# A change to a kernel

A Trainium2 kernel in Tile for eight cores. Each change is traced through the code before it is run; then its result is given, and at the end why.

## The inputs

From the reference program:

~~~python
D_MODEL = 1024
BATCH = 1
SEQ = 512
DEPTH = 2
N_MIXERS = 2
N_SSD = (DEPTH + 1) // 2
N_GMLP = DEPTH // 2
SSD_EXPAND = 2
SSD_INNER = SSD_EXPAND * D_MODEL
SSD_HEADDIM = 64
SSD_HEADS = SSD_INNER // SSD_HEADDIM
SSD_GROUPS = 8
SSD_STATE = 128
SSD_CONV_DIM = SSD_INNER + 2 * SSD_GROUPS * SSD_STATE
SSD_IN_DIM = 2 * SSD_INNER + 2 * SSD_GROUPS * SSD_STATE + SSD_HEADS
CONV_K = 4
CHUNK = 128
DT_MIN = 0.001
DT_MAX = 0.1
GMLP_INNER = 2 * D_MODEL
GMLP_GROUPS = 16
GMLP_GROUP_DIM = GMLP_INNER // GMLP_GROUPS
GMLP_CHUNK = 128
FFN_DIM = int(math.ceil((8 * D_MODEL / 3) / 256) * 256)
PLE_DIM = 256
RMS_EPS = 1e-6
LN_EPS = 1e-5
kernel_name = 'hybrid_ssd_gmlp_trunk'
_first_inputs = setup_float32
_narrow_inputs = setup_float32
~~~

The reference program's inputs, by name, type and shape, before any split over the cores:

~~~text
x: bfloat16 [1, 512, 1024]
p: bfloat16 [2, 1, 512, 256]
norm_mix: bfloat16 [2, 1024]
norm_ffn: bfloat16 [2, 1024]
ssd_w_in: bfloat16 [1, 1024, 6176]
ssd_conv_w: bfloat16 [1, 4, 4096]
ssd_conv_b: bfloat16 [1, 4096]
ssd_dt_bias: bfloat16 [1, 32]
ssd_a_log: bfloat16 [1, 32]
ssd_d: bfloat16 [1, 32]
ssd_norm_w: bfloat16 [1, 2048]
ssd_w_out: bfloat16 [1, 2048, 1024]
gmlp_w_in: bfloat16 [1, 1024, 4096]
gmlp_b_in: bfloat16 [1, 4096]
gmlp_ln_w: bfloat16 [1, 2048]
gmlp_ln_b: bfloat16 [1, 2048]
gmlp_w_s: bfloat16 [1, 16, 128, 128]
gmlp_b_s: bfloat16 [1, 16, 128]
gmlp_w_out: bfloat16 [1, 2048, 1024]
ffn_w_gate: bfloat16 [2, 1024, 2816]
ffn_w_up: bfloat16 [2, 1024, 2816]
ffn_w_down: bfloat16 [2, 2816, 1024]
ple_w_proj: bfloat16 [2, 256, 1024]
ple_norm: bfloat16 [2, 1024]
ple_gate_norm: bfloat16 [2, 1024]
ple_w_gate: bfloat16 [2, 1024, 1024]
final_norm: bfloat16 [1024]
~~~

## The kernel

This version passes the check below. Parts that the changes do not touch are left out, as marked.

~~~python
from concourse import mybir
import concourse.bass as bass
BF = mybir.dt.bfloat16
HF = mybir.dt.float16
F32 = mybir.dt.float32
ALU = mybir.AluOpType
ACT = mybir.ActivationFunctionType
AX = mybir.AxisListType
G = [list(range(8))]
W8 = ("core_a", "core_b", "hbm")
NP = 4
CP = 4 // NP
N = 128 * CP
NT = 16 * CP
BUFS = {"esq": 1, "ew": 1, "ot": 2, "rws": 1, "sqx": 1, "rwf": 1, "sg": 4, "g": 4, "gss": 4, "xd": 4, "wm": 4, "bt": 4, "xe": 3, "gs": 1, "cbm": 4, "gn": 4}
PART_TILES = ("a2s", "nsq", "nhw", "hns", "nrs", "mid", "hg", "pbase", "prb", "pth", "vv", "bst", "uu", "mv", "lrs", "vn", "gm", "dc")
ROW_TILES = ("esq", "ew", "rws", "rwf", "a2s", "nsq", "nhw", "nrs", "hns", "mid", "sg")
SSD_TILES = ("sqx", "rh", "dtv", "dtn", "cbm", "wm", "xd", "xe", "bt", "sd", "g", "y1", "gs", "gss", "gn")
HOP = {"PE": 0.2, "DVE": 0.13, "ACT": 0.13, "POOL": 0.13}
class Steps:
    def __init__(self):
        self.free = {"PE": 0.3, "DVE": 0.3, "ACT": 0.3, "POOL": 1.3, "DMA": 1.2}
        self.writes, self.live, self.done = {}, [], {}
        self.end, self.cols, self.filler, self.cur = 0.0, {}, None, None
        self.slots, self.held = {"a": [0.0] * 4, "t": [0.0] * 2, "s": [0.0] * 2}, {}
    def pe_rate(self, t):
        k = int((t + 8.6) / 3.4133)
        if self.cols.get(k - 1, 0) < 3060:
            return 1200.0
        return 2400.0 if self.cols.get(k - 2, 0) < 3060 else 1950.0
    def span(self, ap):
        dims = ap.ap
        width = dims[0][0] or 1
        lo = ap.offset % width if isinstance(ap.offset, int) else 0
        return lo, lo + sum((n - 1) * st for st, n in dims[1:]) + 1
    def ready(self, ap):
        lo, hi = self.span(ap)
        w = self.writes.get(ap.name, {})
        if (lo, hi) in w:
            return w[lo, hi]
        return max((t for (a, b), t in w.items() if a < hi and b > lo), default=0.0)
# ... lines 42 to 69 left out
    def alloc(self, tag, name, reads):
        if self.slots[tag]:
            self.slots[tag].remove(min(self.slots[tag]))
        self.held[name] = [tag, reads]
    def move(self, dst, src, nbytes, rate, lat, after=0.0):
        t = max(self.free["DMA"], after)
        if src is not None:
            t = max(t, self.ready(src) + 0.35)
            self.free["POOL"] = max(self.free["POOL"], self.ready(src)) + 0.1
        self.free["DMA"] = t + nbytes / rate
        self.end = max(self.end, self.free["DMA"] + lat)
        self.writes.setdefault(dst.name, {})[self.span(dst)] = self.free["DMA"] + lat
    def add(self, gen, prio, eng="PE", ready=0.0):
        self.live.append([gen, prio, ready, eng, None])
    def spawn(self, gen, eng, prio=0.5):
        self.add(gen, prio, eng, self.end)
    def fire(self, name, at=None):
        self.done[name] = self.end if at is None else at
    def start(self, th):
        t = max(th[2], self.free[th[3] if th[3] in self.free else "PE"])
        if th[3] not in self.free:
            for tag in th[3][2:]:
                t = max(t, min(self.slots[tag], default=1e9))
        return t
# ... lines 94 to 119 left out
    def __init__(self, steps, real, eng):
        self.steps, self.real, self.eng, self.last = steps, real, eng, None
    def __getattr__(self, op):
        f = getattr(self.real, op)
        def call(*a, **k):
            r = f(*a, **k)
            self.last = r
            if op in ("dma_start", "partition_id", "preload_act_table", "preload_act_table_set", "memset", "affine_select"):
                return r
            aps = [x for x in list(a) + [v for n, v in k.items() if n not in ("out", "accum_out")] if hasattr(x, "free_size")]
            outs = [k[n] for n in ("out", "accum_out") if n in k]
            if "out" not in k:
                outs, aps = [aps[0]] + outs, aps[1:]
            self.steps.note(self.eng, op, outs, aps)
            return r
# ... lines 135 to 151 left out
def kernel(tc, ins, outs):
    nc = tc.nc
    E = Steps()
    V, S, P, T = (Engine(E, r, e) for r, e in ((nc.vector, "DVE"), (nc.scalar, "ACT"), (nc.gpsimd, "POOL"), (nc.tensor, "PE")))
    out = outs[0]
    def dep(later, earlier):
        tc.add_manual_dep(
            later.ins,
            earlier.ins.name,
            mybir.DependencyInfo(mybir.DependencyClass.Sync, mybir.DependencyReason.DATA),
            reason="issue order",
        )
    with (
        tc.sbuf_pool(name="const", bufs=1) as cp,
        tc.sbuf_pool(name="common", bufs=3) as common,
        tc.psum_pool(name="ps", bufs=1) as ps,
    ):
        pools = [cp]
        late_cm = []
        tmp_cm = tc.sbuf_pool(name="tmp0", bufs=2)
        tmp0 = tmp_cm.__enter__()
        class wk:
            @staticmethod
            def tile(shape, dt, name):
                return (tmp0 if name in SSD_TILES else common if name in ROW_TILES else late_cm[1]).tile(shape, dt, name=name, bufs=BUFS.get(name, NP if name in PART_TILES else 2))
        early_cm = tc.sbuf_pool(name="early", bufs=1)
        ep = early_cm.__enter__()
        def ct(shape, dt=BF, name=None):
            return pools[-1].tile(shape, dt, name=name)
        def et(shape, dt=BF, name=None):
            return ep.tile(shape, dt, name=name)
        def pt(shape, dt=F32, tag="a", name="pa", reads=1):
            t = ps.tile(shape, dt, tag=tag, name=name, bufs={"a": 4, "t": 2, "s": 2}[tag])
            E.alloc(tag, t[:].name, reads)
            return t
        xr = et([128, 4, 1024], name="xr")
        xin = ins["x"][0].rearrange("(j p) d -> p j d", p=128)
# ... lines 189 to 195 left out
        def D(out, in_):
            r = nc.sync.dma_start(out=out, in_=in_)
            n = out.partition_size() * out.free_size() * 2
            run = in_.ap[-1][1] * 2
            E.move(out, None, n, 335e3 if run >= 512 else 180e3, 0.9, E.free["PE"] if E.live else 0.0)
            return r
# ... lines 202 to 251 left out
        V.memset(mhalf[:], -0.5)
        def rsqrt(dst, src):
            p, n = src.shape
            P.tensor_tensor(dst, src, mhalf[0:p, 0:n], ALU.pow)
        wg, wu, wd, wpg, wpp = [], [], [], [], []
        def load_ffn(l):
            g = ct([128, 8, 352], name=f"wg{l}")
            d1 = nc.sync.dma_start(out=g[:], in_=ins["ffn_w_gate"][l].rearrange("(k p) c -> p k c", p=128))
            u = ct([128, 8, 352], name=f"wu{l}")
            nc.sync.dma_start(out=u[:], in_=ins["ffn_w_up"][l].rearrange("(k p) c -> p k c", p=128))
            d = ct([128, 3, 1024], name=f"wd{l}")
            nc.sync.dma_start(out=d[:, 0:2, :], in_=ins["ffn_w_down"][l][0:256, :].rearrange("(k p) c -> p k c", p=128))
            nc.sync.dma_start(out=d[0:96, 2, :], in_=ins["ffn_w_down"][l][256:352, :])
            wg.append(g), wu.append(u), wd.append(d)
        def load_ple(l):
            pp = ct([128, 2, 1024], name=f"wpp{l}")
            nc.sync.dma_start(out=pp[:], in_=ins["ple_w_proj"][l].rearrange("(k p) c -> p k c", p=128))
            pg = ct([128, 8, 1024], name=f"wpg{l}")
            for q in range(2):
                nc.sync.dma_start(out=pg[:, 4 * q : 4 * q + 4, :], in_=ins["ple_w_gate"][l].rearrange("(k p) c -> p k c", p=128)[:, 4 * q : 4 * q + 4, :])
            wpp.append(pp), wpg.append(pg)
# ... lines 273 to 283 left out
        a2a_d, ag_d, st_d, fin_d = {}, {}, {}, {}
        shared = []
        for q in range(NP):
            for s in range(4):
                if s < 2:
                    a2a_d[s, q] = ct([128, 8, 8 * NT], HF if s == 0 else BF, name=f"a2a{s}_{q}")
                    ag_d[s, q] = ct([128, 8, 8, NT], HF, name=f"ag{s}_{q}")
                    shared += [a2a_d[s, q][:], ag_d[s, q][:]]
                else:
                    a2a_d[s, q], ag_d[s, q] = a2a_d[1, q], ag_d[s - 2, q]
            st_d[q] = ct([128, 8, 6 * CP], F32, name=f"st{q}")
            shared.append(st_d[q][:])
            for j in range(CP):
                fin_d[q, j] = ag_d[0, q][:].rearrange("p r o t -> p (r o t)").bitcast(BF)[:, 1024 * j : 1024 * j + 1024]
        with tc.collective(replica_groups=G, shared_outs=shared, sems=(8 + CP) * NP) as cc:
            sems = list(cc.sems)
            def send(dst, src, **kw):
                sem = sems.pop(0)
                n = dst.partition_size() * dst.free_size() * (4 if str(dst.dtype).endswith("32") else 2)
                E.move(dst, src, n, 360e3, 0.45)
                inc = cc.remote_dma_broadcast_einops(dst, src, remote_sem=sem, **kw)
                cc.wait_inc(sem, inc, acquire=[dst])
            pwm = pt([128, 256], F32, "s", "pss")
            for i in range(13):
                T.matmul(pwm[:], onesf[:], warm[:], start=True, stop=True)
            E.slots[E.held.pop(pwm[:].name)[0]].append(E.free["PE"])
            def start_fillers(tag):
                pw = pt([128, 256], F32, tag, "pss" if tag == "s" else "pt")
                def filler():
                    T.matmul(pw[:], onesf[:], warm[:], start=True, stop=True)
                E.filler = filler
# ... lines 315 to 328 left out
            nfin = vec[:, 56:64]
            def vecs(dst, src):
                n = dst.shape[1]
                pv = pt([128, n], BF, "t", "pt")
                T.transpose(pv[:], src[:], ident[0:n, 0:n])
                S.copy(dst[:], pv[:])
# ... lines 335 to 340 left out
            def x_stats(q):
                for j in (2 * q, 2 * q + 1):
                    sqx = wk.tile([128, 1024], BF, name="sqx")
                    S.activation(sqx[:], xr[:, j, :], ACT.Square, accum_out=ssx[:, j : j + 1])
            def x_half(q, ks):
                for k2 in ks:
                    px = pt([128, 2, 256], BF, "t", "pt", 2)
                    for kk in range(2):
                        k = 2 * k2 + kk
                        for jj in range(2):
                            T.transpose(px[:, kk, 128 * jj : 128 * jj + 128], xr[:, 2 * q + jj, 128 * k : 128 * k + 128], ident[:])
                    for kk in range(2):
                        k = 2 * k2 + kk
                        V.tensor_scalar(hnT[:, k, 256 * q : 256 * q + 256], px[:, kk, :], nmix[0][:, k : k + 1], None, ALU.mult)
            def x_rs(q):
                sl = slice(2 * q, 2 * q + 2)
                V.tensor_scalar(rsx[:, sl], ssx[:, sl], 1.0 / 1024, 1e-6, ALU.mult, ALU.add)
                rsqrt(rsx[:, sl], rsx[:, sl])
            def x_rsb(q):
                pb = pt([128, 256], F32, "s", "pss")
                for jj in range(2):
                    T.matmul(pb[:, 128 * jj : 128 * jj + 128], rsx[:, 2 * q + jj : 2 * q + jj + 1].to_broadcast((128, 128)), identf[:], start=True, stop=True)
                S.copy(rsb[:, 256 * q : 256 * q + 256], pb[:])
# ... lines 364 to 386 left out
            def decay_dt():
# ... lines 388 to 391 left out
                v = wk.tile([128, 4, 4], F32, name="dtv")
                na = wk.tile([128, 4, 4], F32, name="dtn")
# ... lines 394 to 399 left out
            def decay_da(v, na):
                V.scalar_tensor_tensor(dt[:], v[:], 0.0, na[:], ALU.max, ALU.add)
                V.tensor_tensor(dab[:], dt[:], bc4(aneg[:]), ALU.mult)
                pm = pt([128, 4, 12], F32, "s", "pss")
                for j in range(4):
                    for i, mt in enumerate((tri, stri, onesf)):
                        T.matmul(pm[:, j, 4 * i : 4 * i + 4], mt[:], dab[:, j, :], start=True, stop=True)
                S.activation(sm[:], pm[:], ACT.Exp)
            def decay_rh(j):
                rh = wk.tile([128, 4, 128], BF, name="rh")
                V.tensor_tensor(
                    rh[:],
                    tri[:].unsqueeze(1).to_broadcast((128, 4, 128)),
                    dab[:, j, :].unsqueeze(2).to_broadcast((128, 4, 128)),
                    ALU.mult,
                )
                return rh
            def decay_lm(j, rh):
                pl = pt([128, 512], F32, "s", "pss")
                T.matmul(pl[:], stri[:], rh[:], start=True, stop=True)
                S.activation(Lm[:, j, :], pl[:], ACT.Exp)
            def aneg_exp():
                S.activation(aneg[:], hv[:, 1, :], ACT.Exp)
            def aneg_neg():
                V.tensor_scalar(aneg[:], aneg[:], -1.0, None, ALU.mult)
# ... lines 425 to 445 left out
            def in_xbc(q, c):
                t0, N = 256 * q, 256
                w = (wx[:, :, 0:128], wx[:, :, 128:256], wb[:], wc[:])[c]
                pp = pt([128, N])
                for k in range(8):
                    T.matmul(pp[:], w[:, k, :], hnT[:, k, t0 : t0 + N], start=k == 0, stop=k == 7)
                return pp
            def pre_evac(q, c, pp):
                V.tensor_tensor(pre[:, c, 3 + 256 * q : 259 + 256 * q], pp[:], rsb[:, 256 * q : 256 * q + 256], ALU.mult)
# ... lines 455 to 459 left out
                def tail():
                    S.activation(xbc[:, c, t0 : t0 + N], pp[:], ACT.Silu, bias=vec1[:, 16 + c : 17 + c])
                    convs[q] += 1
                    if convs[q] == 4:
                        E.fire(f"conv{q}")
                    return
                    yield
                E.spawn(tail(), "ACT")
            convs = [0, 0]
            def in_z(j):
                pp = pt([128, 256])
                for k in range(8):
                    T.matmul(pp[:], hnT[:, k, 128 * j : 128 * j + 128], wz[:, k, :], start=k == 0, stop=k == 7)
                def tail():
                    S.activation(sz[:, j, :], pp[:], ACT.Silu, scale=rsx[:, j : j + 1])
                    E.fire(f"z{j}")
                    return
                    yield
                E.spawn(tail(), "ACT")
# ... lines 479 to 482 left out
            def state_chain():
                for j in range(3):
# ... lines 485 to 494 left out
                    if j < 2:
                        yield "POOL"
                        sd = wk.tile([128, 256], F32, name="sd")
                        P.tensor_tensor(h4(sd[:]), h4(st[:, j + 1, :]), hb(sm[:, j + 1, 8:12]), ALU.mult)
            def ssd_chunk(j):
                yield ("PEt", f"conv{j // 2}")
                cs = slice(128 * j, 128 * j + 128)
                B, C = xbc[:, 2, cs], xbc[:, 3, cs]
# ... lines 503 to 508 left out
                bts[j] = bt = wk.tile([128, 128], BF, name="bt")
                S.copy(bt[:], ptk[:, 256:384])
                yield ("DVE", 0)
                xd = wk.tile([128, 256], BF, name="xd")
                V.tensor_tensor(h4(xd[:]), h4(ptk[:, 0:256]), hb(dt[:, j, :]), ALU.mult)
                cbm = wk.tile([128, 128], BF, name="cbm")
                V.tensor_tensor(cbm[:], pcb, tri[:], ALU.mult)
                yield ("POOL", 0.45)
                if j < 3:
                    xes[j] = xe = wk.tile([128, 256], BF, name="xe")
# ... lines 519 to 521 left out
                wm = wk.tile([128, 4, 128], BF, name="wm")
# ... lines 523 to 532 left out
                g = wk.tile([128, 256], F32, name="g")
                if j > 0:
                    y1 = wk.tile([128, 256], F32, name="y1")
# ... lines 536 to 541 left out
                gs = wk.tile([128, 256], BF, name="gs")
                ss = wk.tile([128, 1], F32, name="gss")
# ... lines 544 to 549 left out
                gn = wk.tile([128, 256], HF, name="gn")
                V.tensor_scalar(gn[:], g[:], ss[:], None, ALU.mult)
                yield "PEt"
                pg = pt([128, 2, 128], HF, "t", "pt", 2)
                for m in range(2):
                    T.transpose(pg[:, m, :], gn[:, 128 * m : 128 * m + 128], identh[:])
                yield "ACT"
                S.activation(yT[:, 0, cs], pg[:, 0, :], ACT.Copy, scale=vec1[:, 20:21])
                yield ("DVE", 0)
                V.tensor_scalar(yT[:, 1, cs], pg[:, 1, :], vec1[:, 21:22], None, ALU.mult)
                E.fire(f"y{j}")
            def partial_send(s, q, rows, movs, prio):
                src = wk.tile([128, 8, 8, NT], HF if s == 0 else BF, "a2s")
                per = 512 // N
                left = [8 // per]
                def evac(o2, pp):
                    dst = src[:, :, per * o2 : per * o2 + per, :].rearrange("p s o t -> p o s t")
                    sv = pp[:].rearrange("p o (s t) -> p o s t", t=NT)
                    if o2 % 2:
                        S.copy(dst, sv)
                    else:
                        V.tensor_copy(dst, sv)
                    left[0] -= 1
                    if not left[0]:
                        E.fire(f"a2s{s}{q}")
                    return
                    yield
                for o2 in range(8 // per):
                    if o2:
                        yield ("PEa", 0)
                    pp = pt([128, per, N])
                    for oo in range(per):
                        if oo:
                            yield ("PE", 0)
                        o = per * o2 + oo
                        for i, (w, mv) in enumerate(zip(rows, movs)):
                            T.matmul(pp[:, oo, :], w[:, 128 * o : 128 * o + 128], mv, start=i == 0, stop=i == len(movs) - 1)
                    E.spawn(evac(o2, pp), "ACT" if o2 % 2 else "DVE")
                yield ("POOL", f"a2s{s}{q}")
                send(a2a_d[s, q][:], src[:].rearrange("p s o t -> p s (o t)"), rearrange="R p S f -> S p R f")
                E.cur[1] = prio
                E.fire(f"sent{s}{q}", E.free["POOL"])
            def rows_of(q):
                return h[:, :, NT * q : NT * q + NT]
            def reduce_rows(s, q):
                yield "PEa"
                pp = pt([128, 8, NT])
                for r in range(8):
                    T.matmul(pp[:].rearrange("p o t -> p (o t)"), ident[:], a2a_d[s, q][:, r, :], start=r == 0, stop=r == 7)
                yield "DVE"
                hr = rows_of(q)
                V.tensor_tensor(hr, hr, pp[:], ALU.add)
            def square_rows(q):
                sq = wk.tile([128, 8, NT], BF, name="nsq")
                S.activation(sq[:], rows_of(q), ACT.Square)
                return sq
            def spread(rs, nt):
                pb = pt([128, nt], F32, "s", "pss")
                T.matmul(pb[:], rs[:].to_broadcast((nt, 128)), identf[0:nt, 0:nt], start=True, stop=True)
                return pb
            def norm_rs(nt, sq, up=1.0):
                yield "PEs"
                pn = pt([nt, 1], F32, "s", "pss")
                for o in range(8):
                    T.matmul(pn[:], sq[:, o, :], onesf[:, 0:1], start=o == 0, stop=o == 7)
                yield "DVE"
                rs = wk.tile([nt, 1], F32, name="nrs")
                V.tensor_scalar(rs[:], pn[:], 1.0 / 1024 / up**2, 1e-6 / up**2, ALU.mult, ALU.add)
                yield "POOL"
                rsqrt(rs[:], rs[:])
                return rs
            def norm_send(s, q, w):
                yield "ACT"
                sq = square_rows(q)
                yield ("DVE", 0)
                hr = rows_of(q)
                hw = wk.tile([128, 8, NT], F32, name="nhw")
                V.tensor_tensor(hw[:], hr, w.unsqueeze(2).to_broadcast((128, 8, NT)), ALU.mult)
                rs = yield from norm_rs(NT, sq)
                yield "PEs"
                pb = spread(rs, NT)
                yield "DVE"
                hn = wk.tile([128, 8, NT], HF, name="hns")
                V.tensor_tensor(hn[:], hw[:], pb[:].unsqueeze(1).to_broadcast((128, 8, NT)), ALU.mult)
                yield "POOL"
                send(ag_d[s, q][:].rearrange("p r o t -> p r (o t)"), hn[:].rearrange("p o t -> p (o t)"), repeat="R p f -> S p R f")
                E.cur[1] = 2 + s + q / 10
            def ffn(l, s_in, s_out, q):
                d = ag_d[s_in, q]
                mid = wk.tile([128, 3, N], BF, name="mid")
                def gate(t, M, pp):
                    sg = wk.tile([128, N], F32, name="sg")
                    S.activation(sg[:M, :], pp[:M, :], ACT.Silu)
                    yield ("DVE", f"up{l}{q}{t}")
                    V.tensor_tensor(mid[:M, t, :], sg[:M, :], ups[t][:M, :], ALU.mult)
                    E.fire(f"mid{l}{q}{t}")
                ups = []
                for t in range(3):
                    M = 128 if t < 2 else 96
                    for i, w in enumerate((wg[l], wu[l])):
                        yield "PEa" if t == i == 0 else ("PEa", 0)
                        pp = pt([128, N])
                        for k in range(8):
                            T.matmul(pp[:M, :], w[:, k, 128 * t : 128 * t + M], d[:, :, k, :], start=k == 0, stop=k == 7)
                            if k == 3:
                                yield ("PE", 0)
                        if i == 0:
                            E.spawn(gate(t, M, pp), "ACT")
                        else:
                            ups.append(pp)
                            E.fire(f"up{l}{q}{t}")
                rows = [wd[l][:, 0, :], wd[l][:, 1, :], wd[l][0:96, 2, :]]
                movs = [mid[:, 0, :], mid[:, 1, :], mid[0:96, 2, :]]
                yield ("PEa", f"mid{l}{q}2")
                yield from partial_send(s_out, q, rows, movs, q / 10)
            eh = ct([128, 2, 8, 64], F32, name="eh")
            def ple_embed(l):
# ... lines 667 to 671 left out
                sq = wk.tile([128, 8, 64], BF, name="esq")
                S.activation(sq[:], pe[:], ACT.Square)
                yield ("DVE", 0.6)
                ew = wk.tile([128, 8, 64], F32, name="ew")
                V.scalar_tensor_tensor(ew[:], pe[:], 0.5, nple[l].unsqueeze(2).to_broadcast((128, 8, 64)), ALU.mult, ALU.mult)
                rs = yield from norm_rs(64, sq)
                yield "PEs"
                pb = spread(rs, 64)
                yield "DVE"
                V.tensor_tensor(eh[:, l, :, :], ew[:], pb[:].unsqueeze(1).to_broadcast((128, 8, 64)), ALU.mult)
                E.fire(f"embed{l}")
            def ple(l, q):
                hr = rows_of(q)
                e = eh[:, l, :, NT * q : NT * q + NT]
                yield ("DVE", f"embed{l}")
                hg = wk.tile([128, 8, NT], HF, name="hg")
                V.scalar_tensor_tensor(hg[:], hr, 1.0 / 16, nplg[l].unsqueeze(2).to_broadcast((128, 8, NT)), ALU.mult, ALU.mult)
                base = wk.tile([128, 8, NT], F32, name="pbase")
                rb = wk.tile([128, NT], F32, name="prb")
                def side():
                    sq = square_rows(q)
                    rs = yield from norm_rs(NT, sq)
                    yield "PEs"
                    pb = spread(rs, NT)
                    yield "DVE"
                    V.tensor_copy(rb[:], pb[:])
                    E.fire(f"rb{l}{q}")
                    yield "POOL"
                    P.tensor_tensor(base[:], hr, e, ALU.add)
                    E.fire(f"base{l}{q}")
                E.add(side(), q / 10 - 0.05, "ACT", E.cur[2])
                yield "PEa"
                pp = pt([128, 8, NT])
                for o in range(8):
                    for k in range(8):
                        T.matmul(pp[:, o, :], wpg[l][:, k, 128 * o : 128 * o + 128], hg[:, k, :], start=k == 0, stop=k == 7)
                    if o == 3:
                        yield ("PE", 0)
                yield ("DVE", f"rb{l}{q}")
                th = wk.tile([128, 8, NT], F32, name="pth")
                V.tensor_tensor(th[:], pp[:], rb[:].unsqueeze(1).to_broadcast((128, 8, NT)), ALU.mult)
                yield "ACT"
                S.activation(th[:], th[:], ACT.Tanh, scale=8.0)
                yield ("DVE", f"base{l}{q}")
                V.tensor_tensor(th[:], th[:], e, ALU.mult)
                V.tensor_tensor(hr, base[:], th[:], ALU.add)
            wsT = ct([128, 2, 128], name="wsT")
            Cg = ct([128, 2, 128], F32, name="Cg")
            def gmlp_setup():
                yield "PEt"
                pw = pt([128, 2, 128], BF, "t", "pt")
                for g in range(2):
                    T.transpose(pw[:, g, :], wsn[:, g, :], ident[:])
# ... lines 725 to 731 left out
                rws = wk.tile([1, 2, 2, 128], BF, name="rws")
                rwf = wk.tile([1, 2, 128], F32, name="rwf")
                V.tensor_copy(rwf[:], prs[0:1, :, :])
                yield "DVE"
                V.tensor_copy(rws[:, 0, :, :], rwf[:])
                yield "DVE"
                V.tensor_tensor(rws[:, 1, :, :], rwf[:], rws[:, 0, :, :], ALU.subtract)
                yield "PEs"
                pc = pt([128, 2, 128], F32, "s", "pss")
                for g in range(2):
                    gs = slice(128 * g, 128 * g + 128)
                    T.matmul(pc[:, g, :], lnbr[:, gs], rws[:, 0, g, :], start=True, stop=False)
                    T.matmul(pc[:, g, :], lnbr[:, gs], rws[:, 1, g, :], start=False, stop=False)
                    T.matmul(pc[:, g, :], onesf[0:1, :], bsr[:, g, :], start=False, stop=True)
                yield "DVE"
                V.tensor_copy(Cg[:], pc[:])
            def gmlp(q):
                d = ag_d[1, q]
                wgi, wgo = gw
                vv = wk.tile([128, CP, 256], F32, name="vv")
                bst = wk.tile([128, CP, 6], F32, name="bst")
                uu = wk.tile([128, 2, N], BF, name="uu")
                def gather(jj):
                    dc = wk.tile([128, 8, 128], HF, name="dc")
                    V.tensor_copy(dc[:].rearrange("p k (r i) -> p k r i", i=16), d[:, :, :, 16 * jj : 16 * jj + 16].rearrange("p r k i -> p k r i"))
                    return dc
                left = [CP]
                def v_tail(jj, pp):
                    S.activation(vv[:, jj, :], pp[:], ACT.Gelu)
                    yield "DVE"
                    V.bn_stats(bst[:, jj, :], vv[:, jj, :])
                    left[0] -= 1
                    if not left[0]:
                        yield "POOL"
                        send(st_d[q][:], bst[:].rearrange("p j s -> p (j s)"), repeat="R p f -> S p R f")
                        E.fire(f"stats{q}")
                def v_part(jj, dc):
                    pp = pt([128, 256])
                    for k in range(8):
                        T.matmul(pp[:], dc[:, k, :], wgi[:, k, 256:512], start=k == 0, stop=False)
                        if k == 3:
                            yield ("PE", 0)
                    T.matmul(pp[:], onesf[0:1, :], bvv[:], start=False, stop=True)
                    E.spawn(v_tail(jj, pp), "ACT")
                def u_tail(g, pu):
                    S.activation(
                        uu[:, g, :].rearrange("p (j r i) -> p r j i", j=CP, i=16),
                        pu[:].rearrange("p (r j i) -> p r j i", j=CP, i=16),
                        ACT.Gelu,
                        bias=vec[:, 64 + g : 65 + g],
                    )
                    E.fire(f"uu{q}{g}")
                    return
                    yield
                def u_part(g):
                    pu = pt([128, N])
                    for k in range(8):
                        T.matmul(pu[:], wgi[:, k, 128 * g : 128 * g + 128], d[:, :, k, :], start=k == 0, stop=k == 7)
                        if k == 3:
                            yield ("PE", 0)
                    E.spawn(u_tail(g, pu), "ACT")
                yield "DVE"
                dcs = [gather(jj) for jj in range(CP)]
                yield ("PEa", 0)
                yield from u_part(0)
                for jj in range(CP):
                    yield ("PEa", 0.3)
                    yield from v_part(jj, dcs[jj])
                yield ("PEa", 0)
                yield from u_part(1)
                E.cur[1] = q / 10
                yield ("DVE", f"stats{q}")
                mv = wk.tile([128, CP, 2], F32, name="mv")
                rs = wk.tile([128, CP], F32, name="lrs")
                vn = wk.tile([128, CP, 256], BF, name="vn")
                agg = wk.tile([128, CP, 8, 6], F32, name="agg")
                V.tensor_copy(agg[:], st_d[q][:].rearrange("p r (j s) -> p j r s", s=6))
                for jj in range(CP):
                    V.bn_aggr(mv[:, jj, :], agg[:, jj, :, :].rearrange("p r s -> p (r s)"))
                V.tensor_scalar(rs[:], mv[:, :, 1], 1e-5, None, ALU.add)
                yield "POOL"
                rsqrt(rs[:], rs[:])
                yield "DVE"
                for jj in range(CP):
                    V.tensor_scalar(vn[:, jj, :], vv[:, jj, :], mv[:, jj, 0:1], rs[:, jj : jj + 1], ALU.subtract, ALU.mult)
                gm = wk.tile([128, 2, N], BF, name="gm")
                left2 = [2]
                def m_tail(g, pm):
                    m1 = wk.tile([128, CP, 128], F32, name="m1")
                    V.scalar_tensor_tensor(m1[:], pm[:], vec[:, 66 + g : 67 + g], Cg[:, g, :].unsqueeze(1).to_broadcast((128, CP, 128)), ALU.mult, ALU.add)
                    yield ("DVE", f"uu{q}{g}")
                    V.tensor_tensor(gm[:, g, :], m1[:].rearrange("p j t -> p (j t)"), uu[:, g, :], ALU.mult)
                    left2[0] -= 1
                    if not left2[0]:
                        E.fire(f"gm{q}")
                for g in range(2):
                    yield "PEa" if g == 0 else ("PEa", 0)
                    pm = pt([128, CP, 128])
                    for jj in range(CP):
                        T.matmul(pm[:, jj, :], vn[:, jj, 128 * g : 128 * g + 128], wsT[:, g, :], start=True, stop=True)
                    E.spawn(m_tail(g, pm), "DVE")
                yield ("PEa", f"gm{q}")
                movs = [gm[:, g, :].rearrange("p (j r i) -> p r j i", j=CP, i=16) for g in range(2)]
                yield from partial_send(2, q, [wgo[:, g, :] for g in range(2)], movs, q / 10)
            def final_rows(q):
                hr = rows_of(q)
                yield "DVE"
                hw = wk.tile([128, 8, NT], HF, name="hg")
                V.scalar_tensor_tensor(hw[:], hr, 1.0 / 64, nfin.unsqueeze(2).to_broadcast((128, 8, NT)), ALU.mult, ALU.mult)
                pf = []
                def turn():
                    for i in range(2):
                        if i:
                            yield ("PEa", 0)
                        pf.append(pt([NT, 512]))
                        for o in range(4):
                            T.matmul(pf[i][:, 128 * o : 128 * o + 128], hw[:, 4 * i + o, :], identh[:], start=True, stop=True)
                    E.fire(f"pf{q}")
                E.spawn(turn(), "PEa", q / 10)
                yield ("ACT", 0)
                sq = square_rows(q)
                rs = yield from norm_rs(NT, sq, 64.0)
                yield ("DVE", f"pf{q}")
                ot = wk.tile([NT, 1024], BF, name="ot")
                V.tensor_scalar(ot[:, 0:512], pf[0][:], rs[:], None, ALU.mult)
                yield ("ACT", 0)
                S.activation(ot[:, 512:1024], pf[1][:], ACT.Copy, scale=rs[:])
                yield "POOL" if q == NP - 1 else ("POOL", f"sent3{q + 1}")
                for j in range(CP):
                    send(fin_d[q, j], ot[16 * j : 16 * j + 16, :], repeat="R p f -> S (R p) f")
                for j in range(CP):
                    c = CP * q + j
                    D(out=out[0, 128 * c : 128 * c + 128, :], in_=fin_d[q, j])
            def front():
                x_stats(0)
                aneg_exp()
                x_half(0, (0, 1, 2, 3))
                x_rs(0)
                p0 = [in_xbc(0, 0)]
                x_stats(1)
                x_half(1, (0, 1, 2))
                x_rs(1)
                aneg_neg()
                x_half(1, (3,))
                x_rsb(0)
                vecs(vec1, vr1)
                conv_setup()
                v, na = decay_dt()
                p0.append(in_xbc(0, 1))
                pre_evac(0, 0, p0[0])
                x_rsb(1)
                decay_da(v, na)
                p0.append(in_xbc(0, 2))
                rh = [decay_rh(0), decay_rh(1)]
                pre_evac(0, 1, p0[1])
                decay_lm(0, rh[0])
                p0.append(in_xbc(0, 3))
                decay_lm(1, rh[1])
                pre_evac(0, 2, p0[2])
                rh = [decay_rh(2), decay_rh(3)]
                p1 = [in_xbc(1, 0)]
                decay_lm(2, rh[0])
                pre_evac(0, 3, p0[3])
                decay_lm(3, rh[1])
                S.preload_act_table(ACT.Silu)
                p1.append(in_xbc(1, 1))
                pre_evac(1, 0, p1[0])
                p1.append(in_xbc(1, 2))
                pre_evac(1, 1, p1[1])
                for c in (2, 3, 0, 1):
                    conv(0, c)
                    yield ("PEa", 0)
                start_fillers("s")
                p1.append(in_xbc(1, 3))
                yield "DVE"
                pre_evac(1, 2, p1[2])
                pre_evac(1, 3, p1[3])
                for j in range(2):
                    yield ("PEa", 0)
                    in_z(j)
                for c in (2, 3, 0, 1):
                    yield ("PEa", 0)
                    conv(1, c)
                for j in (2, 3):
                    yield ("PEa", 0)
                    in_z(j)
            left = list(range(NP))
            def part(q):
                for j in range(CP * q, CP * q + CP):
                    yield ("PEa", f"y{j}")
                movs = [yT[:, m, N * q : N * q + N].rearrange("p (j r i) -> p r j i", j=CP, i=16) for m in range(2)]
                yield from partial_send(0, q, [wo[:, m, :] for m in range(2)], movs, q / 10)
                left.remove(q)
                if not left:
                    switch()
                yield ("PE", "own")
                yield from reduce_rows(0, q)
                yield from norm_send(0, q, nffn[0])
                yield from ffn(0, 0, 1, q)
                yield ("PE", "late")
                yield from reduce_rows(1, q)
                yield from ple(0, q)
                yield from norm_send(1, q, nmix[1])
                yield from gmlp(q)
                yield from reduce_rows(2, q)
                yield from norm_send(2, q, nffn[1])
                yield from ffn(1, 2, 3, q)
                E.cur[1] = 4.5 + q / 10 if q < NP - 1 else 0.1
                yield from reduce_rows(3, q)
                yield from ple(1, q)
                yield from final_rows(q)
            def switch():
                early_cm.__exit__(None, None, None)
                tmp_cm.__exit__(None, None, None)
                late_cm.append(tc.sbuf_pool(name="late", bufs=1, reuse_waits="tile"))
                pools.append(late_cm[0].__enter__())
                late_cm.append(pools[-1])
                E.fire("late", E.free["PE"])
                E.add(load_thread(), -2, "PE", E.end)
            def load_thread():
# ... lines 952 to 962 left out
                jobs = []
                def piece(t, src, step, c=slice(None)):
                    for k in range(0, t.shape[1], step):
                        jobs.append((t[:, k : k + step, c], src[:, k : k + step, :]))
# ... lines 967 to 1005 left out
~~~

## The check

Each version is built for the chip and then run in the instruction-level simulator with its race detector on. The run must end, and the outputs must be finite and agree with the reference within bounds. A version can fail by a data race, a semaphore race, a deadlock, NaN or inf, wrong values, a read of memory that it has not written, or a refusal by the build. The simulator fills memory that was never written with NaN and refuses most reads of bytes that still belong to an earlier tile. Tile gives a tile its slot at its first write; tiles of one tag take their slots in the order in which the code first writes them, while other ready work may be reordered; a deadlock over slots is found when the kernel is built.

## Change 1, to the kernel above

~~~diff
--- before.py
+++ after.py
@@ -8,14 +8,14 @@
 AX = mybir.AxisListType
 G = [list(range(8))]
 W8 = ("core_a", "core_b", "hbm")
-NP = 4
-CP = 4 // NP
-N = 128 * CP
-NT = 16 * CP
-BUFS = {"esq": 1, "ew": 1, "ot": 2, "rws": 1, "sqx": 1, "rwf": 1, "sg": 4, "g": 4, "gss": 4, "xd": 4, "wm": 4, "bt": 4, "xe": 3, "gs": 1, "cbm": 4, "gn": 4}
-PART_TILES = ("a2s", "nsq", "nhw", "hns", "nrs", "mid", "hg", "pbase", "prb", "pth", "vv", "bst", "uu", "mv", "lrs", "vn", "gm", "dc")
+CHUNKS = (1, 2, 1)
+NP = len(CHUNKS)
+BUFS = {"esq": 1, "ew": 1, "rws": 1, "sqx": 1, "rwf": 1, "sg": 2, "m1": 2, "dc": 2, "g": 4, "gss": 4, "xd": 4, "wm": 4, "bt": 4, "xe": 3, "gs": 1, "cbm": 4, "gn": 4}
+PART_TILES = ("a2s", "nsq", "nhw", "hns", "nrs", "mid", "sg", "hg", "pbase", "prb", "pth", "vv", "bst", "uu", "mv", "lrs", "vn", "gm", "m1", "agg", "ot", "dc")
 ROW_TILES = ("esq", "ew", "rws", "rwf", "a2s", "nsq", "nhw", "nrs", "hns", "mid", "sg")
 SSD_TILES = ("sqx", "rh", "dtv", "dtn", "cbm", "wm", "xd", "xe", "bt", "sd", "g", "y1", "gs", "gss", "gn")
+def dims(q):
+    return CHUNKS[q], 128 * CHUNKS[q], 16 * CHUNKS[q], sum(CHUNKS[:q])
 HOP = {"PE": 0.2, "DVE": 0.13, "ACT": 0.13, "POOL": 0.13}
 class Steps:
     def __init__(self):
@@ -173,7 +173,11 @@
         class wk:
             @staticmethod
             def tile(shape, dt, name):
-                return (tmp0 if name in SSD_TILES else common if name in ROW_TILES else late_cm[1]).tile(shape, dt, name=name, bufs=BUFS.get(name, NP if name in PART_TILES else 2))
+                if name == "nrs4":
+                    return common.tile(shape, dt, name=name, bufs=1)
+                base = name[:-1] if name[:-1] in PART_TILES else name
+                bufs = BUFS.get(name, 2) if base == name else CHUNKS.count(int(name[-1])) * BUFS.get(base, 1)
+                return (tmp0 if name in SSD_TILES else common if base in ROW_TILES else late_cm[1]).tile(shape, dt, name=name, bufs=bufs)
         early_cm = tc.sbuf_pool(name="early", bufs=1)
         ep = early_cm.__enter__()
         def ct(shape, dt=BF, name=None):
@@ -284,6 +288,7 @@
         a2a_d, ag_d, st_d, fin_d = {}, {}, {}, {}
         shared = []
         for q in range(NP):
+            CP, N, NT, c0 = dims(q)
             for s in range(4):
                 if s < 2:
                     a2a_d[s, q] = ct([128, 8, 8 * NT], HF if s == 0 else BF, name=f"a2a{s}_{q}")
@@ -295,7 +300,7 @@
             shared.append(st_d[q][:])
             for j in range(CP):
                 fin_d[q, j] = ag_d[0, q][:].rearrange("p r o t -> p (r o t)").bitcast(BF)[:, 1024 * j : 1024 * j + 1024]
-        with tc.collective(replica_groups=G, shared_outs=shared, sems=(8 + CP) * NP) as cc:
+        with tc.collective(replica_groups=G, shared_outs=shared, sems=8 * NP + 4) as cc:
             sems = list(cc.sems)
             def send(dst, src, **kw):
                 sem = sems.pop(0)
@@ -559,7 +564,8 @@
                 V.tensor_scalar(yT[:, 1, cs], pg[:, 1, :], vec1[:, 21:22], None, ALU.mult)
                 E.fire(f"y{j}")
             def partial_send(s, q, rows, movs, prio):
-                src = wk.tile([128, 8, 8, NT], HF if s == 0 else BF, "a2s")
+                CP, N, NT, c0 = dims(q)
+                src = wk.tile([128, 8, 8, NT], HF if s == 0 else BF, f"a2s{CP}")
                 per = 512 // N
                 left = [8 // per]
                 def evac(o2, pp):
@@ -590,8 +596,10 @@
                 E.cur[1] = prio
                 E.fire(f"sent{s}{q}", E.free["POOL"])
             def rows_of(q):
-                return h[:, :, NT * q : NT * q + NT]
+                CP, N, NT, c0 = dims(q)
+                return h[:, :, 16 * c0 : 16 * c0 + NT]
             def reduce_rows(s, q):
+                CP, N, NT, c0 = dims(q)
                 yield "PEa"
                 pp = pt([128, 8, NT])
                 for r in range(8):
@@ -600,7 +608,8 @@
                 hr = rows_of(q)
                 V.tensor_tensor(hr, hr, pp[:], ALU.add)
             def square_rows(q):
-                sq = wk.tile([128, 8, NT], BF, name="nsq")
+                CP, N, NT, c0 = dims(q)
+                sq = wk.tile([128, 8, NT], BF, name=f"nsq{CP}")
                 S.activation(sq[:], rows_of(q), ACT.Square)
                 return sq
             def spread(rs, nt):
@@ -613,32 +622,34 @@
                 for o in range(8):
                     T.matmul(pn[:], sq[:, o, :], onesf[:, 0:1], start=o == 0, stop=o == 7)
                 yield "DVE"
-                rs = wk.tile([nt, 1], F32, name="nrs")
+                rs = wk.tile([nt, 1], F32, name="nrs4" if nt == 64 else f"nrs{nt // 16}")
                 V.tensor_scalar(rs[:], pn[:], 1.0 / 1024 / up**2, 1e-6 / up**2, ALU.mult, ALU.add)
                 yield "POOL"
                 rsqrt(rs[:], rs[:])
                 return rs
             def norm_send(s, q, w):
+                CP, N, NT, c0 = dims(q)
                 yield "ACT"
                 sq = square_rows(q)
                 yield ("DVE", 0)
                 hr = rows_of(q)
-                hw = wk.tile([128, 8, NT], F32, name="nhw")
+                hw = wk.tile([128, 8, NT], F32, name=f"nhw{CP}")
                 V.tensor_tensor(hw[:], hr, w.unsqueeze(2).to_broadcast((128, 8, NT)), ALU.mult)
                 rs = yield from norm_rs(NT, sq)
                 yield "PEs"
                 pb = spread(rs, NT)
                 yield "DVE"
-                hn = wk.tile([128, 8, NT], HF, name="hns")
+                hn = wk.tile([128, 8, NT], HF, name=f"hns{CP}")
                 V.tensor_tensor(hn[:], hw[:], pb[:].unsqueeze(1).to_broadcast((128, 8, NT)), ALU.mult)
                 yield "POOL"
                 send(ag_d[s, q][:].rearrange("p r o t -> p r (o t)"), hn[:].rearrange("p o t -> p (o t)"), repeat="R p f -> S p R f")
                 E.cur[1] = 2 + s + q / 10
             def ffn(l, s_in, s_out, q):
+                CP, N, NT, c0 = dims(q)
                 d = ag_d[s_in, q]
-                mid = wk.tile([128, 3, N], BF, name="mid")
+                mid = wk.tile([128, 3, N], BF, name=f"mid{CP}")
                 def gate(t, M, pp):
-                    sg = wk.tile([128, N], F32, name="sg")
+                    sg = wk.tile([128, N], F32, name=f"sg{CP}")
                     S.activation(sg[:M, :], pp[:M, :], ACT.Silu)
                     yield ("DVE", f"up{l}{q}{t}")
                     V.tensor_tensor(mid[:M, t, :], sg[:M, :], ups[t][:M, :], ALU.mult)
@@ -681,13 +692,14 @@
                 V.tensor_tensor(eh[:, l, :, :], ew[:], pb[:].unsqueeze(1).to_broadcast((128, 8, 64)), ALU.mult)
                 E.fire(f"embed{l}")
             def ple(l, q):
+                CP, N, NT, c0 = dims(q)
                 hr = rows_of(q)
-                e = eh[:, l, :, NT * q : NT * q + NT]
+                e = eh[:, l, :, 16 * c0 : 16 * c0 + NT]
                 yield ("DVE", f"embed{l}")
-                hg = wk.tile([128, 8, NT], HF, name="hg")
+                hg = wk.tile([128, 8, NT], HF, name=f"hg{CP}")
                 V.scalar_tensor_tensor(hg[:], hr, 1.0 / 16, nplg[l].unsqueeze(2).to_broadcast((128, 8, NT)), ALU.mult, ALU.mult)
-                base = wk.tile([128, 8, NT], F32, name="pbase")
-                rb = wk.tile([128, NT], F32, name="prb")
+                base = wk.tile([128, 8, NT], F32, name=f"pbase{CP}")
+                rb = wk.tile([128, NT], F32, name=f"prb{CP}")
                 def side():
                     sq = square_rows(q)
                     rs = yield from norm_rs(NT, sq)
@@ -708,7 +720,7 @@
                     if o == 3:
                         yield ("PE", 0)
                 yield ("DVE", f"rb{l}{q}")
-                th = wk.tile([128, 8, NT], F32, name="pth")
+                th = wk.tile([128, 8, NT], F32, name=f"pth{CP}")
                 V.tensor_tensor(th[:], pp[:], rb[:].unsqueeze(1).to_broadcast((128, 8, NT)), ALU.mult)
                 yield "ACT"
                 S.activation(th[:], th[:], ACT.Tanh, scale=8.0)
@@ -746,13 +758,14 @@
                 yield "DVE"
                 V.tensor_copy(Cg[:], pc[:])
             def gmlp(q):
+                CP, N, NT, c0 = dims(q)
                 d = ag_d[1, q]
                 wgi, wgo = gw
-                vv = wk.tile([128, CP, 256], F32, name="vv")
-                bst = wk.tile([128, CP, 6], F32, name="bst")
-                uu = wk.tile([128, 2, N], BF, name="uu")
+                vv = wk.tile([128, CP, 256], F32, name=f"vv{CP}")
+                bst = wk.tile([128, CP, 6], F32, name=f"bst{CP}")
+                uu = wk.tile([128, 2, N], BF, name=f"uu{CP}")
                 def gather(jj):
-                    dc = wk.tile([128, 8, 128], HF, name="dc")
+                    dc = wk.tile([128, 8, 128], HF, name=f"dc{CP}")
                     V.tensor_copy(dc[:].rearrange("p k (r i) -> p k r i", i=16), d[:, :, :, 16 * jj : 16 * jj + 16].rearrange("p r k i -> p k r i"))
                     return dc
                 left = [CP]
@@ -801,10 +814,10 @@
                 yield from u_part(1)
                 E.cur[1] = q / 10
                 yield ("DVE", f"stats{q}")
-                mv = wk.tile([128, CP, 2], F32, name="mv")
-                rs = wk.tile([128, CP], F32, name="lrs")
-                vn = wk.tile([128, CP, 256], BF, name="vn")
-                agg = wk.tile([128, CP, 8, 6], F32, name="agg")
+                mv = wk.tile([128, CP, 2], F32, name=f"mv{CP}")
+                rs = wk.tile([128, CP], F32, name=f"lrs{CP}")
+                vn = wk.tile([128, CP, 256], BF, name=f"vn{CP}")
+                agg = wk.tile([128, CP, 8, 6], F32, name=f"agg{CP}")
                 V.tensor_copy(agg[:], st_d[q][:].rearrange("p r (j s) -> p j r s", s=6))
                 for jj in range(CP):
                     V.bn_aggr(mv[:, jj, :], agg[:, jj, :, :].rearrange("p r s -> p (r s)"))
@@ -814,10 +827,10 @@
                 yield "DVE"
                 for jj in range(CP):
                     V.tensor_scalar(vn[:, jj, :], vv[:, jj, :], mv[:, jj, 0:1], rs[:, jj : jj + 1], ALU.subtract, ALU.mult)
-                gm = wk.tile([128, 2, N], BF, name="gm")
+                gm = wk.tile([128, 2, N], BF, name=f"gm{CP}")
                 left2 = [2]
                 def m_tail(g, pm):
-                    m1 = wk.tile([128, CP, 128], F32, name="m1")
+                    m1 = wk.tile([128, CP, 128], F32, name=f"m1{CP}")
                     V.scalar_tensor_tensor(m1[:], pm[:], vec[:, 66 + g : 67 + g], Cg[:, g, :].unsqueeze(1).to_broadcast((128, CP, 128)), ALU.mult, ALU.add)
                     yield ("DVE", f"uu{q}{g}")
                     V.tensor_tensor(gm[:, g, :], m1[:].rearrange("p j t -> p (j t)"), uu[:, g, :], ALU.mult)
@@ -834,9 +847,10 @@
                 movs = [gm[:, g, :].rearrange("p (j r i) -> p r j i", j=CP, i=16) for g in range(2)]
                 yield from partial_send(2, q, [wgo[:, g, :] for g in range(2)], movs, q / 10)
             def final_rows(q):
+                CP, N, NT, c0 = dims(q)
                 hr = rows_of(q)
                 yield "DVE"
-                hw = wk.tile([128, 8, NT], HF, name="hg")
+                hw = wk.tile([128, 8, NT], HF, name=f"hg{CP}")
                 V.scalar_tensor_tensor(hw[:], hr, 1.0 / 64, nfin.unsqueeze(2).to_broadcast((128, 8, NT)), ALU.mult, ALU.mult)
                 pf = []
                 def turn():
@@ -852,7 +866,7 @@
                 sq = square_rows(q)
                 rs = yield from norm_rs(NT, sq, 64.0)
                 yield ("DVE", f"pf{q}")
-                ot = wk.tile([NT, 1024], BF, name="ot")
+                ot = wk.tile([NT, 1024], BF, name=f"ot{CP}")
                 V.tensor_scalar(ot[:, 0:512], pf[0][:], rs[:], None, ALU.mult)
                 yield ("ACT", 0)
                 S.activation(ot[:, 512:1024], pf[1][:], ACT.Copy, scale=rs[:])
@@ -860,7 +874,7 @@
                 for j in range(CP):
                     send(fin_d[q, j], ot[16 * j : 16 * j + 16, :], repeat="R p f -> S (R p) f")
                 for j in range(CP):
-                    c = CP * q + j
+                    c = c0 + j
                     D(out=out[0, 128 * c : 128 * c + 128, :], in_=fin_d[q, j])
             def front():
                 x_stats(0)
@@ -917,9 +931,10 @@
                     in_z(j)
             left = list(range(NP))
             def part(q):
-                for j in range(CP * q, CP * q + CP):
+                CP, N, NT, c0 = dims(q)
+                for j in range(c0, c0 + CP):
                     yield ("PEa", f"y{j}")
-                movs = [yT[:, m, N * q : N * q + N].rearrange("p (j r i) -> p r j i", j=CP, i=16) for m in range(2)]
+                movs = [yT[:, m, 128 * c0 : 128 * c0 + N].rearrange("p (j r i) -> p r j i", j=CP, i=16) for m in range(2)]
                 yield from partial_send(0, q, [wo[:, m, :] for m in range(2)], movs, q / 10)
                 left.remove(q)
                 if not left:
~~~

### Trace

1. Hunks in order.
 - Constants: `CHUNKS = (1, 2, 1)`, `NP` is 3, global `CP`, `N`, `NT` go; `BUFS`, `PART_TILES` edited; `dims(q)` gives `(CP, N, NT, c0)`.
 - `wk.tile`: slots from the digit at the end of a name; `nrs4` gets one slot in `common`.
 - Shared buffers: `a2a_d`, `ag_d`, `st_d`, `fin_d` sized per part; `sems=8 * NP + 4`.
 - `partial_send`, `rows_of`, `reduce_rows`, `square_rows`, `norm_rs`, `norm_send`, `ffn`, `ple`, `gmlp`, `final_rows`, `part`: local dimensions, digit-suffixed tags, offsets from `c0`.

2. `dims`: q=0 gives (1,128,16,0), q=1 (2,256,32,1), q=2 (1,128,16,3). Rows of `h` are 0..15, 16..47, 48..63: all 64, each once. Columns of `yT` are 0..127, 128..383, 384..511: also a full cover.

3. Scope. `CP, N, NT, c0 = dims(q)` in the body of `kernel` makes these names locals of `kernel`. Could a nested function without its own `dims` take a wrong value? After the loop they hold part 2's 1, 128, 16, the same as the old globals. `in_xbc` sets its own `N`. `spread` and `norm_rs` take `nt`. Nested `gather`, `evac`, `gate`, `turn` sit inside functions that call `dims`. Whether unprinted lines use a removed name cannot be seen (lines 189 to 251, `conv`, `run`, `load_thread`, `own_rows`).

4. `wk.tile` names. For `"a2s2"`, `name[:-1]` is `"a2s"`, so bufs = `CHUNKS.count(2) * 1` = 1; `"a2s1"` gets 2. `"sg1"` gets 2*2 = 4, `"sg2"` 2; `"dc1"` 4, `"dc2"` 2; `"m11"` 4, `"m12"` 2. Does an old name lose its last letter into `PART_TILES` by accident? `gss`→`gs`, `gs`→`g`, `y1`→`y`, `bt`→`b`, `rws`→`rw`, `esq`→`es`: none is in the tuple. Pools: `base in ROW_TILES` keeps a2s, nsq, nhw, nrs, hns, mid, sg in `common`, which exists before `switch`; the others go to `late_cm[1]` as before. `hg`, `vv` and `ot` are first written after `yield ("PE", "late")`, and `norm_rs(64, ...)` uses `nrs4` in `common`.

5. Semaphores. Each `send` pops one. A part makes 4 `partial_send`, 3 `norm_send`, one stats send and `CP` final sends: 9 + 10 + 9 = 28. `8 * 3 + 4` = 28, so `sems.pop(0)` never meets an empty list, and each semaphore has one send per core.

6. Front of part 1. `yield ("PEa", f"y{j}")` for j in range(1, 3) waits for y1 and y2. `movs` are `yT[:, m, 128:384]` with `"p (j r i) -> p r j i"`, j=2, i=16, so r=8: 256 columns ordered r, j, i. `per` = 512 // 256 = 2, four trips; `pp` is [128, 2, 256] F32 = 2048 bytes, exactly one bank. Each `T.matmul` writes 256 fp32 columns. The group for oo=0 is complete before the group for oo=1 starts, so clearing bits across the bank with the second start loses no open partial sum; the Trainium skill's PSUM page says the flag clears bits, not data. `evac` views `pp` as o, s=8, t=32 and `src[:, :, 2*o2 : 2*o2+2, :]` as o, s, t; the last trip o2=3 covers o=6,7. `left` starts at 4 and reaches 0. Destination core s gets t = 16j+i, matching `h[:, :, 16:48]`.

7. `reduce_rows(0, 1)`: `a2a_d[0, 1]` is [128, 8, 256]; the moving slice has 256 columns, `pp` [128, 8, 32] is 1024 bytes. (o, t) order agrees with the sent `"p s o t -> p s (o t)"`. `norm_rs(32)` writes `nrs2` [32, 1]; `spread` broadcasts it to (32, 128) against `identf[0:32, 0:32]`. `hn` goes into `ag_d[s, 1]` as r, (o t). In `ffn`, `d[:, :, k, :]` is r=8, t=32: 256 columns, and `mid` keeps that (r, t) order into `partial_send`.

8. `gmlp(1)`. `gather(0)` and `gather(1)` take `16*jj : 16*jj+16` of t and write (r, i) order: the 128 tokens of one chunk. Two `dc2` slots hold both. `v_tail` fires stats only when `left` falls from 2 to 0, after both `bst[:, jj, :]` are written. `st_d[1]` is [128, 8, 12]; `agg` [128, 2, 8, 6] is written by one copy, then read per jj. `rsqrt(rs[:], rs[:])` needs `mhalf[0:128, 0:2]`; is it two wide? `x_rs` already calls it on `rsx[:, sl]` with two columns, so yes. `u_tail` converts PSUM order (r j i) to SBUF order (j r i); `gm` multiplies in (j t) order; the last `movs` restore r, j, i.

9. `final_rows(1)`: the matmuls write `pf[i]` [32, 512], one bank. `ot2` is [32, 1024]; sends for j=0 and j=1 read partitions 0..15 and 16..31. A start at partition 16 is only used by a DMA, not by a compute operand. `ag_d[0, 1]` has 8*8*32 = 2048 two-byte elements, so `fin_d[1, 0]` and `fin_d[1, 1]` use 0..1023 and 1024..2047. Do they overwrite data that another core still reads in `ffn(1, 2, 3, 1)`? The send depends on `reduce_rows(3, 1)`, which consumes every core's s=3 partials, and each core's partials depend on its gate and up matmuls over `ag_d[2, 1]`. The reads are finished. `c = c0 + j` writes chunks 1 and 2; part 2 writes chunk 3.

10. Slots and deadlock. `a2s2` has one slot for s=0..3: the next write waits for the preceding send, and s=1 needs s=0's reduction anyway. `sg2` has 2 slots for t=0..2: the Silu of t=2 waits for the multiply of t=0, which needs only Silu 0 and up 0, both issued earlier on PE and ACT; PSUM tag `a` has four banks, so gate 2 and held ups fit. `sg1`: four slots, six tiles over two parts, released in the same manner. `vv1`, `mid1`, `hg1`, `pbase1`, `pth1` have one per part of that size, and a part uses one at a time. `nrs4` with one slot: the tile for l=1 waits for `spread` of l=0, which needs nothing from l=1. `yield ... f"sent3{q + 1}"` makes part 0 wait for sent31 and part 1 for sent32; part 2 takes plain `"POOL"`. None of these waits on an earlier part. No cycle appears.

11. Space. `a2s` is 2*2048 + 4096 = 8192 as before; the shared buffers keep their sums. `common` grows by about 2048 through `sg`. `late` grows by 4096 (`dc`), 3072 (`m1`), 2048 (`ot`) and about 384 (`agg`): about 9.4 KiB. The printed weights, shared buffers and work tiles come to roughly 170 to 180 KiB against the 208 KiB that the Trainium skill's SBUF page gives as usable; the full total cannot be formed, since the allocations of `load_thread` and lines 189 to 251 are left out.

12. Weighing. No certain fault was found. The residual risks are space in `late` and a removed global in an unprinted line. The riskiest new access is the two-half reuse of `ag_d[0, 1]` by `fin_d[1, j]`; `yield from reduce_rows(3, q)` before `final_rows(q)` closes it, and the 2048-element row holds both halves. The forecast is that the version passes; a build refusal for space would be the next most likely result.

Verdict before the run: it passes the check (chance of passing: 80 in 100).

### Result

The version passed the check.

## Why change 1 passed

A near version deadlocked:

~~~text
concourse.bass_interp.DeadlockException: Deadlock detected!
Tile dc2_1782 (needed by I-1783, InstTensorCopy from kernel.py::125) is waiting for a slot of tag 'dc2' (without tag= or offset=, a tile's tag is its name) of pool 'late' (bufs=1); all of that tag's slots are held by dc2_1780.
If the tiles on a line above must be live at the same time, raise bufs= for their tag or give some of them another tag.
Core 0, ins I-1794, InstTensorTensor from kernel.py::125 deadlocked waiting for instruction I-1783, InstTensorCopy from kernel.py::125 to start in instruction I-1794
[cut]
~~~

From that version to this one:

~~~diff
--- before.py
+++ after.py
@@ -11,5 +11,5 @@
 CHUNKS = (1, 2, 1)
 NP = len(CHUNKS)
-BUFS = {"esq": 1, "ew": 1, "rws": 1, "sqx": 1, "rwf": 1, "sg": 2, "m1": 2, "g": 4, "gss": 4, "xd": 4, "wm": 4, "bt": 4, "xe": 3, "gs": 1, "cbm": 4, "gn": 4}
+BUFS = {"esq": 1, "ew": 1, "rws": 1, "sqx": 1, "rwf": 1, "sg": 2, "m1": 2, "dc": 2, "g": 4, "gss": 4, "xd": 4, "wm": 4, "bt": 4, "xe": 3, "gs": 1, "cbm": 4, "gn": 4}
 PART_TILES = ("a2s", "nsq", "nhw", "hns", "nrs", "mid", "sg", "hg", "pbase", "prb", "pth", "vv", "bst", "uu", "mv", "lrs", "vn", "gm", "m1", "agg", "ot", "dc")
 ROW_TILES = ("esq", "ew", "rws", "rwf", "a2s", "nsq", "nhw", "nrs", "hns", "mid", "sg")
~~~

The place most easily broken is the two-chunk part in `gmlp`. `dcs = [gather(jj) for jj in range(CP)]` first-writes both `dc` tiles before `v_part` issues any matmul that reads one. For q=1, `CP` is 2, so two tiles of tag `dc2` are live together.

`wk.tile` gives `dc2` `CHUNKS.count(2) * BUFS.get("dc", 1)` slots. With `"dc": 2` in `BUFS` that is 1 * 2 = 2, and part 1 makes only two such tiles in the whole run, so neither copy waits for a release. `dc1` gets 2 * 2 = 4 slots for two tiles.

The near version differs only by lacking `"dc": 2`, so `dc2` had one slot. Its message says so: `dc2_1782`, needed by the copy I-1783, waits while `dc2_1780` holds the only slot, and the InstTensorTensor I-1794 waits for I-1783 to start.

The first tile is freed only by the `v_part(0, ...)` matmuls. Likely these stand on the TensorE queue behind work that needs I-1794 or a later Vector instruction; the message is cut there.

The deciding rule comes from the message: tiles of one tag that must be live together need that many `bufs`.

On a chip. No chip run of this version is shown, and a pass in the simulator leaves that open.

The trace in hindsight. The forecast was right. Step 8 decided it: "Two `dc2` slots hold both", with the slot count from step 4. The near version's run confirms that one slot is too few.

Step 10 is false in "`sg1`: four slots, six tiles over two parts": each part calls `ffn` twice with three tiles each, so twelve tiles use those slots. The release argument is unaffected.

Step 11's "roughly 170 to 180 KiB" holds for what it names: the printed weights of both layers, shared buffers and work tiles recount to about 174 KiB. As the step says, it is not the full total. Its growth figures recount correctly: 4096 + 3072 + 2048 + 384 = 9600 bytes.

Step 12 named the `fin_d` reuse as riskiest, although the neighbouring failure was in `dc2`.

The pass settles the doubts about space and about removed globals in unprinted lines.

To carry over. When a change splits a slot pool into tags by part size, count for each new tag how many tiles are first written before the first one's last reader is issued, and compare that with the slots the formula gives. Here a list built over `range(CP)` needs `CP` slots in the two-chunk part.
